# A change to a kernel

A Trainium2 kernel in raw Bass. Each change is traced through the code before it is run; then its result is given, and at the end why.

## The inputs

From the reference program:

~~~python
D_MODEL = 1024
BATCH = 1
SEQ = 256
DEPTH = 2
POOL_WINDOWS = (2, 4, 8, 16)
POOL_GROUP = 128
POOL_WIDTH = POOL_GROUP * len(POOL_WINDOWS)
ATTN_HEADS = 8
HEAD_DIM = 64
ATTN_WIDTH = ATTN_HEADS * HEAD_DIM
MOBA_BLOCK = 256
MOBA_TOPK = 3
Q_CHUNK = 64
RNN_BLOCKS = 10
RNN_BLOCK = 128
RNN_WIDTH = RNN_BLOCKS * RNN_BLOCK
RNN_CONV = 4
RG_C = 8.0
D_FF = 2816
FFN_CONV = 3
EPS = 1e-6
NEG_INF = -1e30
N_EVEN = (DEPTH + 1) // 2
N_ODD = DEPTH // 2
N_MIXERS = 2
N_SSD_LAYERS = (DEPTH + N_MIXERS - 1) // N_MIXERS
N_MLA_LAYERS = DEPTH // N_MIXERS
N_SUBLAYERS = 3
FFN_RES_WEIGHT = 0.5
NORM_EPS = 1e-6
SSD_EXPAND = 2
D_INNER = SSD_EXPAND * D_MODEL
SSD_HEAD_DIM = 64
SSD_HEADS = D_INNER // SSD_HEAD_DIM
SSD_GROUPS = 8
SSD_HEADS_PER_GROUP = SSD_HEADS // SSD_GROUPS
SSD_STATE = 128
SSD_CONV = 5
SSD_CHUNK = 128
SSD_CONV_CH = D_INNER + 2 * SSD_GROUPS * SSD_STATE
SSD_IN = D_INNER + SSD_CONV_CH + 2 * SSD_HEADS
SSD_NORM_GROUP = D_INNER // SSD_GROUPS
MLA_HEADS = 16
def setup_inputs(seed=0):
    out = dict(first_inputs(seed))
    for name, value in second_inputs(seed + 1).items():
        if name != "x":
            out[name + "_2"] = value
    return out
def setup_inputs(seed=0):
    import zlib
    import numpy as np
    out = dict(_drawn_inputs(seed))
    spreads = {}
    factors = {'pa_q_gain': 4.872,
     'pa_k_gain': 5.288,
     'rg_conv_b': 2.82,
     'rg_b_a': 8.0,
     'rg_b_x': 8.0,
     'ffn_conv_b': 4.939,
     'ssd_conv_b_2': 7.462,
     'ssd_d_2': 8.0,
     'ssd_norm_g_2': 3.054,
     'mla_q_norm_g_2': 8.0,
     'mla_kv_norm_g_2': 7.453,
     'mla_q_head_g_2': 8.0,
     'mla_k_head_g_2': 8.0}
    for name, (base, spread) in spreads.items():
        noise = np.random.default_rng([zlib.crc32(name.encode()), seed]).standard_normal(out[name].shape)
        drawn = base * np.exp(spread * noise) if base else spread * noise
        out[name] = jnp.asarray(drawn.astype(out[name].dtype))
    for name, factor in factors.items():
        out[name] = (out[name] * factor).astype(out[name].dtype)
    return out
~~~

## The kernel

This version passes the check below. Parts that the changes do not touch are left out, as marked.

~~~python
from contextlib import ExitStack
import numpy as np
import concourse.bass as bass
from concourse import mybir
F32 = mybir.dt.float32
F32R = mybir.dt.float32r
I32 = mybir.dt.int32
BF16 = mybir.dt.bfloat16
ALU = mybir.AluOpType
ACT = mybir.ActivationFunctionType
AX = mybir.AxisListType
P = 128
T = 256
D = 1024
KD = D // P
# ... lines 16 to 18 left out
RAW = 4
# ... lines 20 to 95 left out
SSD_TILES = [8 + SSD_KINDS[:_s].count("X") if SSD_KINDS[_s] == "X" else SSD_KINDS[:_s].count("B")
# ... lines 97 to 143 left out
def build(nc, x, slabs, par, con, tab, small, cvec, pos, wmod, out):
    with ExitStack() as ctx:
# ... lines 146 to 151 left out
        raw = sb("raw", [P, RAW, SLAB])
        hi = sb("hi", [P, SPLIT, SLAB], F32R)
        lo = sb("lo", [P, SPLIT, SLAB], F32R)
        X = sb("X", [P, KD, T])
# ... lines 156 to 170 left out
        MOD = sb("MOD", [P, 2 * 72])
        MG = sb("MG", [P, 2 * 24])
        GT = sb("GT", [P, 2 * 24])
        R = sb("R", [P, 2 * T])
        c4 = sb("c4", [P, 4 * RNN])
        tiny = sb("tiny", [P, 256])
        zero = sb("zero", [1, P], BF16)
        CS = sb("CS", [P, T])
        CSQ = sb("CSQ", [P, 2, T])
        acr = sb("acr", [P, 3 * P], F32R)
        cols = sb("cols", [P, 4, 64])
        identr = sb("identr", [P, P], F32R)
        selr = sb("selr", [P, 64], F32R)
        maskr = sb("maskr", [P, 2 * P], F32R)
        XG = over("XG", [P, KD, T], F32, hl_at)
        XGS = over("XGS", [P, KD, T + 2], F32, hl_at)
        TAIL = 12 * T * 4
        GG = over("GG", [P, RNN, T], F32, hh_at + TAIL)
        IX = over("IX", [P, RNN, T], F32, hl_at + TAIL)
        TH = over("TH", [P, RNN, T], F32, hl_at)
        XS = over("XS", [P, 16, T], F32, hh_at)
        XST = over("XST", [P, 16, 2, P], F32, hl_at)
        EX = [over(f"EX{k}", [P, 6, P], F32, at + 16 * T * 4 + k // 2 * 6 * P * 4)
              for k, at in enumerate((hh_at, hl_at, hh_at, hl_at))]
        QH = over("QH", [P, MLA_H, T], F32, hh_at)
        KH = over("KH", [P, MLA_H, T], F32, hl_at)
        LAST_TANH, HALVES = S[:, 3584:4096], tiny[:, 240:252]
        MT = [S[:, at:at + 512] for at in (1024, 1536, 2560, 3072)]
        SW = A2[:, 0:12, :].rearrange("p a (b c) -> p (a b) c", c=P)
        INV = A2[:, 12:16, :]
        DIST = A1[:, 8:10, :].rearrange("p a t -> p (a t)")
        VT1 = A1[:, 10:14, :].rearrange("p (k a) t -> p k (a t)", k=2)
        VT2 = A2[:, 0:8, :].rearrange("p (k a) t -> p k (a t)", k=2)
        KR, KN = A2[:, 9, :], A1[:, 8:16, :]
        LHL = HHL[:, :, 16:21, :]
        LH, LL = HH[:, 16:21, :], HL[:, 16:21, :]
        KPART, KVAR = A2[0:16, 10, :], A2[0:16, 11, :]
        KSPLIT = over("KSPLIT", [P, 2, T], F32R, a2_at + 12 * T * 4)
        PAD = 16
        UP = over("UP", [P, 3, 4, PAD + T], F32, hh_at)
        QKF = A1[0:16, 14, :]
        SLOPE = over("SLOPE", [P, HEADS1, P], F32R, hh_at + 14 * T * 4)
        DISTR = over("DISTR", [P, 2 * T], F32R, hh_at + 18 * T * 4)
        psum = ctx.enter_context(nc.psum_tensor("psum", [P, 8, 512], F32))
        bank = [psum[:, b, :] for b in range(8)]
        names = """par_loaded con_loaded ident_loaded slab_begun second_begun late_loaded hi_ready lo_ready slab_used even_evacuated odd_evacuated
            x_ready h_ready pair_summed lows_summed lows_added resid_ready squares_ready squares_folded sum_ready
            norm_ready xg_ready raw_kept shift_kept raw_made row_kept diag_ready spread_ready scaled_ready xh_ready lin_ready gelu_ready
            half_kept gate_made hidden_made hh_made first_queries vec_steps act_steps pool_steps identr_ready cond_ready cond_loaded
            mod_used mod_ready zero_ready angle_ready table_ready decay_z
            decay_u decay_l c4_ready qk_kept qk_sum qk_root qk_factor qk_spread qk_ready vt_ready
            pooled pool_mixed slopes_made dist_rounded cat_hi scores_ready shift_ready exp_ready prob_ready
            turn_ready turned_ready head_ready ri_ready it_ready ix_ready rg_exp
            rg_arg rg_root rg_evacuated rg_gate rg_state rg_high silu_ready conv_kept gate_kept dt_z dt_u dt_log dt_kept dt_ln exponents_ready xs_turn xs_turned
            col_turn cols_ready cb_ready expo_ready decay_made mt_ready y_ready yz_ready
            ysq_ready ysum_ready ysum_kept yroot_ready ydiag_ready yspread_ready yn_ready
            yh_ready lat_kept lat_sum lat_root lat_hi lat_row pe_scaled rope_summed
            rope_kept mq_kept mq_sum mq_var mq_root mq_ready mk_made mk_kept mk_sum mk_var mk_root
            mk_factor mk_spread mk_ready mv_made mv_kept out_stored""".split()
        q = {name: sem(name) for name in names}
        x_loaded = [sem(f"x_loaded{k}") for k in range(4)]
        raw_loaded = [sem(f"raw_loaded{k}") for k in range(RAW)]
        mod_loaded = [sem(f"mod_loaded{k}") for k in range(MODW)]
        evacuated = (q["even_evacuated"], q["odd_evacuated"])
        block = ctx.enter_context(nc.Block())
        def col(name, k=0, i=None, step=0):
            if name == "nmix0":
                return CN[:, CON["first_gain"] + k:CON["first_gain"] + k + 1]
            at = COL[name] + k
            return PAR[:, at:at + 1] if i is None else PAR[:, bass.ds(i * step + at, 1)]
        def col_span(name, w, k=0):
            return PAR[:, COL[name] + k:COL[name] + k + w]
        def con_mat(name, w=P):
            return CN[:, CON[name]:CON[name] + w]
        ident, ones = con_mat("ident"), con_mat("ones")
        def up_count(name, s):
            return evacuated[s % 2], (EV0, OD0)[s % 2][name] + s // 2 + 1
        def ssd_count(s):
            return (q["conv_kept"], SSD_CONV[s] + 1) if s in SSD_CONV else (q["gate_kept"], SSD_GATE[s] + 1)
        @block.sync
# ... lines 251 to 257 stand in the diff
            sp.dma_start(raw[:, 1, 0:HALF], slabs[1][:, 0:HALF]).then_inc(q["second_begun"], 16)
            sp.dma_start(raw[:, 1, HALF:], slabs[1][:, HALF:]).then_inc(raw_loaded[1], 16)
            sp.dma_start(PAR[:, :], par[:, :]).then_inc(q["par_loaded"], 16)
            sp.dma_start(CN[:, front:], con[:, front:]).then_inc(q["con_loaded"], 16)
            def load(k, n):
                if n - RAW in FIRST:
                    sp.wait_ge(q["slab_used"], n - RAW + 1)
                else:
                    sp.wait_ge(q["lo_ready"], 2 * (SPLITS[n - RAW] + 1))
                sp.dma_start(raw[:, k, :], slabs[n]).then_inc(raw_loaded[k], 16)
            for n in range(2, RAW):
                sp.dma_start(raw[:, n, :], slabs[n]).then_inc(raw_loaded[n], 16)
            for k in range(MODW):
# ... lines 271 to 282 stand in the diff
                sp.dma_start(out[:, m:m + w, :], X[:, m:m + w, :]).then_inc(q["out_stored"], 16)
            sp.wait_ge(q["out_stored"], 80)
        @block.tensor
        def _(pe):
            mm = nc.tensor.matmul
            norms = [0]
            def three(dst, n, j, xh, xl, start):
                k = SPLITS[n] % SPLIT
                wh, wl = hi[:, k, j * P:(j + 1) * P], lo[:, k, j * P:(j + 1) * P]
                mm(dst, wh, xh, start=start, stop=False, skip_group_check=True)
                mm(dst, wh, xl, start=False, stop=False, skip_group_check=True)
                return mm(dst, wl, xh, start=False, stop=False, skip_group_check=True)
            def up_slab(stage, s, i=None):
                n = N0[stage] + s
                b = bank[(n + MLA_SHIFT) % 4 if stage == "mla_out" else n % 4]
                if s >= 4 or i is not None:
                    e, v = up_count(stage, s)
                    pe.wait_ge(e, plus(v - 2, i, 2))
                for m in range(2):
                    pe.wait_ge(q["lo_ready"], plus(2 * SPLITS[n] + m + 1, i, 8))
                    for kt in range(KD):
                        last = three(b[:, m * T:(m + 1) * T], n, m * KD + kt,
                                     XH[:, kt, :], XL[:, kt, :], start=(m == 0 and kt == 0))
                last.then_inc(q["slab_used"], 1)
            def high_ready(preps, kt):
                if preps in (2, 12):
                    pe.wait_ge(q["cat_hi"], KD * (preps // 12) + kt + 1)
                else:
                    pe.wait_ge(q["xh_ready"], KD * (norms[0] - 1) + kt + 1)
            def ssd_slab(s):
                n = N0["ssd_in"] + s
                if s >= 4:
                    pe.wait_ge(*ssd_count(s - 4))
                for m in range(1 if SSD_KINDS[s] == "D" else 2):
                    pe.wait_ge(q["lo_ready"], 2 * SPLITS[n] + (2 if SSD_KINDS[s] == "D" else m + 1))
                    for kt in range(KD):
                        last = three(bank[n % 4][:, m * T:(m + 1) * T], n, m * KD + kt,
                                     XH[:, kt, :], XL[:, kt, :], start=(m == 0 and kt == 0))
                last.then_inc(q["slab_used"], 1)
            def raw_slab(stage, dst, wide=T, bank_of_sums=3):
                n, k = N0[stage], norms[0]
                norms[0] += 1
                if k:
                    pe.wait_ge(q["resid_ready"], 8 * (k - 1) + 4)
                source = XG if wide == T else XGS
                sums = bank[bank_of_sums]
                def part(kt, ms=(0, 1)):
                    pe.wait_ge(q["xg_ready"], KD * k + kt + 1)
                    for m in ms:
                        at = slice((m * KD + kt) * P, (m * KD + kt + 1) * P)
                        last = mm(dst(m), raw[:, n % RAW, at], source[:, kt, 0:wide],
                                  start=(kt == 0 and (m == 0 or wide > T)), stop=False, skip_group_check=True)
                    return last
                def column_sums():
                    pe.wait_ge(q["squares_folded"], k + 1)
                    for j in range(2):
                        last = mm(sums[:, j * WIDE:(j + 1) * WIDE], S[:, j * P:(j + 1) * P],
                                  ones[:, 0:WIDE], start=(j == 0), stop=False, skip_group_check=True)
                    last.then_inc(q["sum_ready"], 1)
                def spread():
                    pe.wait_ge(q["diag_ready"], k + 1)
                    mm(bank[4][:, 0:T], ones, R[:, 0:T], start=True, stop=True).then_inc(q["spread_ready"], 1)
                if n == 0:
                    column_sums()
                    pe.wait_ge(q["slab_begun"], 16)
                    for kt in range(KD):
                        if kt == 3:
                            spread()
                        part(kt, (0,))
                    pe.wait_ge(raw_loaded[0], 16)
                    for kt in range(KD):
                        last = part(kt, (1,))
                else:
                    pe.wait_ge(raw_loaded[n % RAW], 16 * (n // RAW + 1))
                    for kt in range(KD):
                        last = part(kt)
                        if kt == 3:
                            column_sums()
                        if kt == 5:
                            spread()
# ... lines 363 to 865 left out
            n = N0["mla_ukv"]
            for m in range(8):
                if m % 4 == 0:
                    pe.wait_ge(q["lo_ready"], 2 * SPLITS[n] + m // 4 + 1)
                if m % 2 == 0:
                    pe.wait_ge(q["mq_kept"], 3 + m // 2)
                    pe.wait_ge(q["mq_ready"], 3 + m // 2)
                for kt in range(2):
                    last = three(bank[key_banks[m // 2]][:, m % 2 * T:(m % 2 + 1) * T], n, 2 * m + kt,
                                 LH[:, 3 + kt, :], LL[:, 3 + kt, :], start=(m % 2 == 0 and kt == 0))
                if m % 2:
                    last.then_inc(q["mk_made"] if m < 7 else q["slab_used"], 1)
            mq_sum(6)
            mq_sum(7)
            pe.wait_ge(q["mq_ready"], 8)
            for u in range(8):
                if u % 2 == 0:
                    pe.wait_ge(q["mk_kept"], u // 2 + 1)
                last = mm(bank[5][0:16, 0:T], CN[:, CON["heads"] + 14 - 2 * u:CON["heads"] + 30 - 2 * u],
                          S[:, 2048 + u * T:2048 + (u + 1) * T], start=(u == 0), stop=(u == 7),
                          skip_group_check=True)
            last.then_inc(q["mk_sum"], 1)
            n = N0["mla_ukv"] + 1
            def values(r):
                half, j = r // 2, r % 2
                if r == 0:
                    pe.wait_ge(q["lo_ready"], 2 * SPLITS[n] + 2)
                    pe.wait_ge(q["rope_kept"], 1)
                if r == 2:
                    pe.wait_ge(q["mk_var"], 1)
                for kt in range(2):
                    at = kt * D + half * 512
                    xh, xl = LH[:, 3 + kt, j * P:(j + 1) * P], LL[:, 3 + kt, j * P:(j + 1) * P]
                    wh, wl = hi[:, SPLITS[n] % SPLIT, at:at + 512], lo[:, SPLITS[n] % SPLIT, at:at + 512]
                    mm(bank[3 + r][:, :], xh, wh, start=(kt == 0), stop=False, skip_group_check=True)
                    mm(bank[3 + r][:, :], xh, wl, start=False, stop=False, skip_group_check=True)
                    last = mm(bank[3 + r][:, :], xl, wh, start=False, stop=(kt == 1), skip_group_check=True)
                last.then_inc(q["mv_made"] if r < 3 else q["slab_used"], 1)
            def mk_spread(k):
                if k == 0:
                    pe.wait_ge(q["mk_factor"], 1)
                    pe.wait_ge(q["mq_root"], 1)
                if k >= 2:
                    pe.wait_ge(q["mk_ready"], 2 * k)
                b = bank[7 if k else 2]
                for t in range(2):
                    h = 4 * (k // 2) + k % 2 + 2 * t
                    for part in range(2):
                        last = mm(b[:, t * T:(t + 1) * T], identr[0:16, h:h + 1].to_broadcast([16, P]),
                                  KSPLIT[0:16, part, :], start=(t == 0 and part == 0), stop=False,
                                  skip_group_check=True)
                last.then_inc(q["mk_spread"], 1)
            values(0)
            values(1)
            mk_spread(0)
            mk_spread(1)
            values(2)
            values(3)
            mk_spread(2)
            def key_ready(h):
                if h == 2:
                    pe.wait_ge(q["mv_kept"], 4)
                pe.wait_ge(q["mk_ready"], 4 * (h // 4) + (4 if h % 2 else 2))
            def next_spread(h):
                if h in (0, 3, 4, 7, 8):
                    mk_spread({0: 3, 3: 4, 4: 5, 7: 6, 8: 7}[h])
            scores, heads_rest = attention(HEADS1, MLA_H,
                      lambda h, j: QH[:, h, j * P:(j + 1) * P],
                      lambda h: KH[:, h, :],
                      lambda h, k: VT2[:, k, h * 64:(h + 1) * 64], (0, 1, 6), "exp_ready", 12,
                      next_spread, key_ready,
                      lambda: paced_up(N0["mla_out"], 12, range(KD), MLA_SHIFT, range(0, 6)))
            for h in range(3):
                scores(h)
            heads_rest(3)
            paced_up(N0["mla_out"], 12, range(KD), MLA_SHIFT, range(6, KD + 1))
            for s in range(1, 4):
                up_slab("mla_out", s)
            pe.wait_ge(q["resid_ready"], RESID["mla_out"] + 4)
            gated_stage("g11_up", 13, 6)
# ... lines 946 to 953 stand in the diff
                if n >= NSLABS or n - 2 in FIRST and not ahead:
                    return
                k = SPLITS[n]
                if n == 1:
                    act.wait_ge(q["second_begun"], 16)
                else:
                    act.wait_ge(raw_loaded[n % RAW], plus(16 * (n // RAW + 1), i, 16))
                if k >= SPLIT:
                    act.wait_ge(q["slab_used"], plus(HALVED[k - SPLIT] + 1, i, 4))
                for h in range(2):
                    if n == 1 and h == 1:
                        act.wait_ge(raw_loaded[1], 16)
                    at = slice(h * HALF, (h + 1) * HALF)
                    f(hi[:, k % SPLIT, at], raw[:, n % RAW, at], ACT.Copy).then_inc(q["hi_ready"], 1)
            def down_stage(stage, between={}):
                loops = SLABS[stage] // 4 if SLABS[stage] > 8 and not between else 0
                if loops:
                    with act.Fori(0, loops) as i:
                        for s in range(4):
                            split_hi(N0[stage] + s + 2, i)
                for s in range(4 * loops, SLABS[stage] - 1):
                    split_hi(N0[stage] + s + 2)
                    if s in between:
                        between[s]()
            norms = [0]
            def norm(stage, gain=None, layer=0, shift=None, bank_of_sums=3, then=None):
                k, n = norms[0], N0[stage]
                norms[0] += 1
                at = None if shift is None else 72 * layer + shift
                f(tiny[:, 61:62], tiny[:, 60:61], ACT.Sqrt)
                if shift is not None:
                    if k:
                        act.wait_ge(q["resid_ready"], 8 * (k - 1) + 2)
                    f(XGS[:, :, T:T + 2], MOD[:, at:at + 8].rearrange("p (a t) -> p a t", t=1).to_broadcast([P, KD, 2]),
                      ACT.Copy)
                def scaled(kt):
                    if shift is None:
                        f(XG[:, kt, :], X[:, kt, :], ACT.Copy, scale=col(gain, kt)).then_inc(q["xg_ready"], 1)
                    else:
                        f(XGS[:, kt, 0:T], X[:, kt, :], ACT.Copy,
                          scale=MG[:, at // 3 + kt:at // 3 + kt + 1]).then_inc(q["xg_ready"], 1)
                for m, w in ((0, 2), (2, 2), (4, 2), (6, 1), (7, 1)):
                    if k:
                        act.wait_ge(q["resid_ready"], 8 * (k - 1) + m + w)
                    elif m < 7:
                        act.wait_ge(x_loaded[m // 2], 16)
                    f(S[:, m * T:(m + w) * T], X[:, m:m + w, :].rearrange("p a t -> p (a t)"),
                      ACT.Square).then_inc(q["squares_ready"], w)
                    if k == 0 and m == 0:
                        act.wait_ge(q["ident_loaded"], 16)
                    if m == 0 or k and m < 6:
                        scaled(m)
                        scaled(m + 1)
                def root():
                    act.wait_ge(q["sum_ready"], k + 1)
                    f(tiny[:, 52:54], bank[bank_of_sums][:, 0:2 * WIDE:WIDE], ACT.Sqrt, scale=1.0 / D,
                      bias=tiny[:, 59:60]).then_inc(q["norm_ready"], 1)
                for kt in range(6 if k else 2, KD):
                    scaled(kt)
                    if k == 0 and kt == 5:
                        root()
                if k:
                    root()
                if k:
                    split_hi(n + 2, ahead=True)
                for kt in range(KD):
                    if k == 0 and kt == 2:
                        split_hi(1)
                    act.wait_ge(q["scaled_ready"], 8 * k + kt + 1)
                    if shift is None:
                        f(XH[:, kt, :], S[:, kt * T:(kt + 1) * T], ACT.Copy).then_inc(q["xh_ready"], 1)
                    else:
                        f(XH[:, kt, :], S[:, kt * T:(kt + 1) * T], ACT.Identity,
                          bias=MOD[:, at + kt:at + kt + 1]).then_inc(q["xh_ready"], 1)
                f(R[:, T:2 * T], bank[4][:, 0:T], ACT.Copy).then_inc(q["row_kept"], 1)
                if k == 0:
                    split_hi(n + 2, ahead=True)
                if then is not None:
                    f(tiny[:, 61:62], tiny[:, 60:61], then)
            raws = [0]
# ... lines 1034 to 1463 left out
        def _(dve):
# ... lines 1465 to 1469 left out
            def split_lo(n, i=None, halves=(0, 1), ahead=False):
# ... lines 1471 to 1475 left out
                for h in halves:
                    dve.wait_ge(q["hi_ready"], plus(2 * k + h + 1, i, 8))
                    at = slice(h * HALF, (h + 1) * HALF)
                    v.tensor_tensor(lo[:, k % SPLIT, at], raw[:, n % RAW, at],
# ... lines 1480 to 1509 left out
            def low_sums(stage, gate):
                for k in range(4):
# ... lines 1512 to 1515 left out
                    if gate is None:
                        v.tensor_tensor(X[:, 2 * k:2 * k + 2, :], psum[:, 2 * k:2 * k + 2, T:2 * T],
                                        X[:, 2 * k:2 * k + 2, :], ALU.add).then_inc(q["lows_added"], 2)
                    else:
                        for m in (2 * k, 2 * k + 1):
                            stt(out=X[:, m, :], in0=psum[:, m, T:2 * T], scalar=GT[:, gate + m:gate + m + 1],
                                in1=X[:, m, :], op0=ALU.mult, op1=ALU.add).then_inc(q["lows_added"], 1)
            def residual(stage, gate=None, more=True):
# ... lines 1524 to 1528 left out
                for k in range(4):
# ... lines 1530 to 1548 left out
                    if gate is None and k < 3:
                        v.tensor_tensor(X[:, 2 * k:2 * k + 2, :], sums, X[:, 2 * k:2 * k + 2, :],
                                        ALU.add).then_inc(q["resid_ready"], 2)
                    elif gate is None:
                        for m in (6, 7):
                            v.tensor_tensor(X[:, m, :], sums[:, m % 2, :], X[:, m, :],
                                            ALU.add).then_inc(q["resid_ready"], 1)
                    else:
                        for m in (2 * k, 2 * k + 1):
                            stt(out=X[:, m, :], in0=sums[:, m % 2, :],
                                scalar=GT[:, gate + m:gate + m + 1], in1=X[:, m, :],
# ... lines 1560 to 1564 left out
            def norm(stage, gain=None, shift=None):
# ... lines 1566 to 1585 left out
                for kt in range(KD):
                    g = col(gain, kt) if shift is None else MG[:, gain + kt:gain + kt + 1]
                    stt(out=S[:, kt * T:(kt + 1) * T], in0=X[:, kt, :], scalar=g, in1=bank[4][:, 0:T],
# ... lines 1589 to 1696 left out
            def attention(done, heads, banks, first, also, scale=None, first_keys=T):
                depth = 3
                def maxima(h):
# ... lines 1700 to 1702 left out
                    step.link(v.tensor_reduce(t[:, 0:2], s, AX.X, ALU.max))
# ... lines 1704 to 2237 left out
def _layout(i):
# ... lines 2239 to 2244 left out
    cuts = {"B": 4096, "X": 2048, "Z": 0}
# ... lines 2246 to 2321 left out
~~~

## The check

Each version is built for the chip and then run in the instruction-level simulator with its race detector on. The run must end, and the outputs must be finite and agree with the reference within bounds. A version can fail by a data race, a semaphore race, a deadlock, NaN or inf, wrong values, a read of memory that it has not written, or a refusal by the build. The simulator fills memory that was never written with NaN and refuses most reads of bytes that still belong to an earlier tile.

## Change 1, to the kernel above

~~~diff
--- before.py
+++ after.py
@@ -251,7 +251,7 @@
         def _(sp):
             front = CON["pair64"]
             sp.dma_start(CN[:, 0:front], con[:, 0:front]).then_inc(q["ident_loaded"], 16)
-            for k in (0, 2):
+            for k in range(4):
                 sp.dma_start(X[:, 2 * k:2 * k + 2, :], x[:, 2 * k:2 * k + 2, :]).then_inc(x_loaded[k], 16)
             sp.dma_start(raw[:, 0, 0:HALF], slabs[0][:, 0:HALF]).then_inc(q["slab_begun"], 16)
             sp.dma_start(raw[:, 0, HALF:], slabs[0][:, HALF:]).then_inc(raw_loaded[0], 16)
@@ -271,12 +271,12 @@
                 sp.dma_start(modw[:, k, :], wmod[k]).then_inc(mod_loaded[k], 16)
             done, loaded = units_after(), MODW
             for n in range(RAW, NSLABS):
-                load(n % RAW, n)
                 while loaded < min(MODS, done[n - RAW] + MODW):
                     k = loaded % MODW
                     sp.wait_ge(q["mod_used"], loaded - MODW + 1)
                     sp.dma_start(modw[:, k, :], wmod[loaded]).then_inc(mod_loaded[k], 16)
                     loaded += 1
+                load(n % RAW, n)
             assert loaded == MODS
             for m, w in ((0, 2), (2, 2), (4, 2), (6, 1), (7, 1)):
                 sp.wait_ge(q["resid_ready"], RESID["g11_down"] + m + w)
@@ -946,8 +946,6 @@
         @block.scalar
         def _(act):
             f = nc.scalar.activation
-            for k in (1, 3):
-                act.dma_start(X[:, 2 * k:2 * k + 2, :], x[:, 2 * k:2 * k + 2, :]).then_inc(x_loaded[k], 16)
             def split_hi(n, i=None, ahead=False):
                 if n in FIRST:
                     n += 1
~~~

### Trace

1. The hunks.
 - Hunk 1, sync block: `for k in (0, 2)` becomes `range(4)`. Touches X[:, 0:8, :], x and x_loaded[0..3].
 - Hunk 2, sync block: `load(n % RAW, n)` moves from before the `while loaded < ...` loop to after it. Touches raw slot n % 4, modw slot loaded % MODW, raw_loaded, mod_loaded, and the waits on slab_used/lo_ready and mod_used.
 - Hunk 3, scalar block: the two `act.dma_start(X[:, 2 * k:2 * k + 2, :], ...)` for k in (1, 3) go.

2. Hunks 1 and 3 together. Before: sync loads pairs 0 and 2, scalar pairs 1 and 3. After: sync issues k=0 (X[:, 0:2]), k=1 (2:4), k=2 (4:6), k=3 (6:8). Each X byte is still loaded once, and each x_loaded[k] still gets one increment of 16. Destinations are disjoint, and both issuers are HWDGE engines doing a plain same-layout copy, so the operands stay legal.

3. Does any reader depend on the old queue split? In the scalar `norm` with k == 0, the loop has m = 0, 2, 4, 6, 7. `elif m < 7: act.wait_ge(x_loaded[m // 2], 16)` waits on x_loaded[0], [1], [2], [3] for m = 0, 2, 4, 6; m = 7 lies in pair 3, already waited for. `scaled(0)` and `scaled(1)` read pair 0 after its wait; `scaled(kt)` for kt 2..7 follow all four waits. The Trainium skill's DMA page says completion is not FIFO per issuing engine and that each in-flight transfer wants its own semaphore; x_loaded[k] is separate per pair, with full count 16. Order on the queue therefore carries no correctness here.

4. Do removed scalar instructions take a wait with them? They had none. The scalar stream begins without them, and the X waits named in step 3 remain. Sync issues the four X loads before any wait_ge, so they cannot be blocked. The slab 0 and slab 1 loads that follow keep slab_begun, raw_loaded[0], second_begun and raw_loaded[1].

5. Hunk 2, hazards on data. `load(k, n)` still waits `slab_used` >= n-RAW+1 or `lo_ready` >= 2*(SPLITS[n-RAW]+1) before writing raw slot n % 4. Each modw write still waits `mod_used` >= loaded-MODW+1 just before it. The guards travel with their DMAs, and the number and order of increments per raw_loaded[k] and mod_loaded[k] are unchanged. No race is opened.

6. Hunk 2, deadlock. Let s = n-RAW. The last transfer in the while loop has loaded = done[s]+MODW-1, so it waits mod_used >= done[s] (unless MODS caps it). Before, slab s+4 was issued ahead of that wait, and slab s+5 behind it. Now slab s+4 is also behind it. First trip: n=4, at most a wait mod_used >= done[0], then load slab 4. Middle trip: n=20, at most a wait for done[16], then slab 20. Last: n=NSLABS-1, capped by MODS. Can the first done[s] units finish while only slabs up to s+3 are loaded?

7. Which engines might wait on raw slab s+4 before that unit? On the scalar engine, `down_stage` issues `split_hi(N0[stage] + s + 2)`, and `norm` issues `split_hi(n + 2, ahead=True)`, so the printed lookahead is two slabs. Beside slab s the furthest printed raw_loaded wait is for s+2, or s+3 with the `n in FIRST: n += 1` adjustment. Both were issued in earlier trips: slab s+3 was loaded in trip n-1, before this wait. The tensor engine's direct reads in `raw_slab` wait on raw_loaded of their own slab, or, for the first half of slab 0, on slab_begun. No printed line before slab s is consumed waits for slab s+4.

8. Do mod units themselves need a later slab? They use modw and mod_loaded, and the units up to done[s] use loads up to index done[s]-1. By trip n all loads below min(MODS, done[s-1]+MODW) have been issued, and within the trip the loads up to done[s]+MODW-1 go one by one, each waiting only for a unit MODW earlier. The load of index j waits for unit j-MODW, whose data was loaded earlier. No cycle arises there. The body of `units_after`, and the engine that increments mod_used, are left out; the name and the index done[n - RAW] place these units after slab s, not s+4.

9. End: `assert loaded == MODS` counts the same loads, since the loop bounds are unchanged. The output stores follow with five increments, 5*16 = 80, matching the wait.

10. Weighing. No race, semaphore or coverage fault is found. The riskiest altered wait is the one on mod_used now ahead of `load(n % RAW, n)`; the limit `done[n - RAW] + MODW` ties it to units belonging to slab n-4, while the printed splits look ahead two or three slabs, already loaded. The left-out placement of the units keeps a deadlock as the only real alternative. Forecast: a pass.

Verdict before the run: it passes the check (chance of passing: 82 in 100).

### Result

The version passed the check. It also gave the right result on a Trainium2 chip.

## Why change 1 passed

A near version deadlocked:

~~~text
DeadlockException: Deadlock detected!
simulate(): machine quiescent with 14 timeline(s) still parked — deadlock:
  The program has branches, so an instruction said to be still to come may never run.
  Core 0: ACT is stuck at I-10331 (EventSemaphore, just before kernel.py:998): x_loaded1 (Sem233) is 0 and must be >= 16. Nothing found on this core adds to it.
  Core 0: DVE is stuck at I-13278 (TensorTensor, kernel.py:1499): squares_ready (Sem117) is 2 and must be >= 4. ACT I-10332 (Activation, kernel.py:998) would add 2, but comes 1 instruction after I-10331, where ACT is stuck; 48 more instructions would add to it.
[cut]
~~~

From that version to this one:

~~~diff
--- before.py
+++ after.py
@@ -252,5 +252,5 @@
             front = CON["pair64"]
             sp.dma_start(CN[:, 0:front], con[:, 0:front]).then_inc(q["ident_loaded"], 16)
-            for k in (0, 2):
+            for k in range(4):
                 sp.dma_start(X[:, 2 * k:2 * k + 2, :], x[:, 2 * k:2 * k + 2, :]).then_inc(x_loaded[k], 16)
             sp.dma_start(raw[:, 0, 0:HALF], slabs[0][:, 0:HALF]).then_inc(q["slab_begun"], 16)
~~~

The place where this could most easily have broken is the supply of X. The change removes the scalar engine's loads for `k in (1, 3)`, and the scalar `norm` still waits `act.wait_ge(x_loaded[m // 2], 16)` for m = 0, 2, 4, 6, that is on all four semaphores. The line that keeps it right is `for k in range(4):` in the sync block: it issues pairs 0 to 3, each with `.then_inc(x_loaded[k], 16)`, before any wait on that queue.

The near version differs only in that line, with `(0, 2)`. Its message says ACT is stuck because `x_loaded1 (Sem233) is 0 and must be >= 16` and "Nothing found on this core adds to it". DVE then stops at squares_ready 2 of 4: the m = 0 Square added its 2, and the next Square stands behind the stuck wait.

The rule comes from the code and the message: every semaphore waited on needs an instruction that increments it to the waited value. Moving the loads to one queue is harmless because each pair has its own semaphore and waits for the full 16; the DMA page says issuing engines share the same 16 DMA engines and that only the full count means the data landed.

Moving `load` behind the modw loop kept every guard, and the run ended without a deadlock.

The trace in hindsight. The forecast was right. Steps 2 and 3 decided it: four increments for four waits, on separate semaphores; the near version's message confirms that pairing. Steps 6 to 8 rested on left-out lines: the body of `units_after`, the code that increments mod_used, and the remaining readers of raw. Step 8 inferred the placement of the units from a name and an index, which is a guess; the pass settles in the simulator that the new order of load and modw waits does not deadlock, and the chip run also gave the right result.

To carry over. When DMA issues move from one engine's block to another, list every semaphore that the removed lines incremented and find the line that now increments each one to the value its waiters need. When a guarded load moves behind other waits on the same queue, check also that none of those waits depends on that load.
